# A change to a kernel

A Trainium2 kernel in Tile. Each change is traced through the code before it is run; then its result is given, and at the end why.

## The inputs

From the reference program:

~~~python
D_MODEL = 1024
BATCH = 1
SEQ = 256
DEPTH = 2
GRID_W = 64
CTX_LEN = 256
HEAD_DIM = 64
A_Q_HEADS = 6
A_KV_HEADS = 2
B_HEADS = 6
C_GROUPS = 4
C_WIDTH = C_GROUPS * HEAD_DIM
A_Q_W = A_Q_HEADS * HEAD_DIM
A_KV_W = A_KV_HEADS * HEAD_DIM
B_W = B_HEADS * HEAD_DIM
Q_W = A_Q_W + B_W
KV_W = 2 * A_KV_W + 2 * B_W
MIX_W = A_Q_W + B_W + C_WIDTH
PROJ_W = Q_W + KV_W + 3 * C_WIDTH
PROJ_SPLIT = (A_Q_W, Q_W, Q_W + KV_W, Q_W + KV_W + C_WIDTH, Q_W + KV_W + 2 * C_WIDTH)
KV_SPLIT = (A_KV_W, 2 * A_KV_W, 2 * A_KV_W + B_W)
Q_BLOCK = 128
WIN_R = 8
WIN_C = 16
ROPE_FREQS = HEAD_DIM // 4
ROPE_THETA = 10000.0
CONV_W = 3
FFN_DIM = 2816
N_MOD = 9
EPS = 1e-6
SSD_D_INNER = D_MODEL
SSD_HEADDIM = 64
SSD_HEADS = SSD_D_INNER // SSD_HEADDIM
SSD_GROUPS = 2
SSD_STATE = 128
SSD_CONV = 5
SSD_CHUNK = 128
MLSTM_D = D_MODEL
MLSTM_HEADS = 8
MLSTM_HEADDIM = MLSTM_D // MLSTM_HEADS
MLSTM_CHUNK = 128
GLA_HEADS = 4
GLA_DK = D_MODEL // 2
GLA_DV = D_MODEL
GLA_RANK = 16
GLA_TAU = 16.0
def setup_inputs(seed=0):
    out = dict(first_inputs(seed))
    for name, value in second_inputs(seed + 1).items():
        if name != "x":
            out[name + "_2"] = value
    return out
def setup_inputs(seed=0):
    import zlib
    import numpy as np
    out = dict(_drawn_inputs(seed))
    spreads = {}
    factors = {'qk_g': 7.938, 'rpb': 8.0, 'ab_ig_bias_2': 8.0}
    for name, (base, spread) in spreads.items():
        noise = np.random.default_rng([zlib.crc32(name.encode()), seed]).standard_normal(out[name].shape)
        drawn = base * np.exp(spread * noise) if base else spread * noise
        out[name] = jnp.asarray(drawn.astype(out[name].dtype))
    for name, factor in factors.items():
        out[name] = (out[name] * factor).astype(out[name].dtype)
    return out
~~~

## The kernel

This version passes the check below. Parts that the changes do not touch are left out, as marked.

~~~python
from contextlib import nullcontext
import concourse.bass as bass
from concourse import mybir
F32 = mybir.dt.float32
F32R = mybir.dt.float32r
ALU = mybir.AluOpType
ACTF = mybir.ActivationFunctionType
AXX = mybir.AxisListType.X
NFF = 22
NEG = -1.0e30
VEC = {}
_n = 0
# ... lines 13 to 22 left out
for _name, _w in (("id", 128), ("blk", 2), ("one", 1)):
# ... lines 24 to 40 left out
for _name, _w in (("gf", 128), ("gbk", 128), ("rs", 256), ("w2", 512)):
# ... lines 42 to 44 left out
TPB = 8
ADA = []
for _k in range(3):
    for _c in range(8):
        ADA += [_k * 24 + _c, _k * 24 + 8 + _c]
    ADA += [_k * 24 + 16 + _c for _c in range(8)]
class Weights:
    def __init__(self, B, src, nblocks):
        self.B, self.src, self.nb = B, src, nblocks
# ... lines 54 to 61 left out
    def _dma(self):
        nc = self.B.nc
        if self.dma_at < self.nb:
            with self.B.tc.high_priority():
                r = self.B.wraw.tile([128, TPB * 128], F32, tag="raw", name="raw")
                nc.sync.dma_start(out=r, in_=self.src[self.dma_at])
            self.raws[self.dma_at] = r
            self.dma_at += 1
    def _split(self, urgent=True):
        nc = self.B.nc
        b = self.split_at
        if b < self.nb:
            while self.dma_at <= b:
                self._dma()
            r = self.raws.pop(b)
            with self.B.tc.high_priority() if urgent else nullcontext():
                eng = nc.gpsimd if self.aside > 0 else nc.vector
                self.aside = max(0, self.aside - 1)
                b0, b1, pool = self.side
                w = 512 if b0 <= b < b1 else TPB * 128
                self.parts[b] = []
                for o in range(0, TPB * 128, w):
                    if w == 512:
                        hi, lo = self.B.parts(pool, 512, "ck", "ws")
# ... lines 86 to 88 left out
                    nc.scalar.activation(out=hi, in_=r[:, o:o + w], func=ACTF.Copy)
# ... lines 90 to 95 left out
            self.held = False
            self.aside = self.B.ASIDE
            while self.split_at <= min((self.pos - 1) // TPB + self.B.LOOK, self.nb - 1):
                self._split(False)
    def take(self, n=1):
        b, i = divmod(self.pos, TPB)
        assert i + n <= TPB
        if i == 0:
            while self.split_at <= min(b if self.held else b + self.B.LOOK, self.nb - 1):
                self._split()
            self.parts.pop(b - 1, None)
        self.pos += n
        hi, lo, j = self.parts[b][i]
        return hi[:, j * 128:(j + n) * 128], lo[:, j * 128:(j + n) * 128]
    def to(self, b):
        while self.split_at < min(b, self.nb):
# ... lines 112 to 117 stand in the diff
    def __init__(self, tc, A, nblocks, stop=None):
        self.tc, self.nc, self.A = tc, tc.nc, A
        self.nblocks = nblocks
        self.stop = stop
        self.evn = 0
        self.rn = {}
    def v(self, name, i=0, n=1):
        o = VEC[name][0] + i
        return self.vec[:, o:o + n]
    def mm3(self, ps, w, x, first, last):
        mm = self.nc.tensor.matmul
        mm(ps, w[0], x[0], start=first, stop=False)
        mm(ps, w[0], x[1], start=False, stop=False)
        mm(ps, w[1], x[0], start=False, stop=last)
    def mm3t(self, ps, x, w, first, last):
        mm = self.nc.tensor.matmul
        mm(ps, x[0], w[0], start=first, stop=False)
        mm(ps, x[0], w[1], start=False, stop=False)
        mm(ps, x[1], w[0], start=False, stop=last)
    def psum(self, name="mm"):
        return self.ps.tile([128, 512], F32, tag="mm", name=name)
    def psmall(self, name="sm"):
        return self.ps.tile([128, 512], F32, tag="sm", bufs=self.SMB, name=name)
    def act(self, out, in_, func=ACTF.Copy, **kw):
        self.nc.scalar.activation(out=out, in_=in_, func=func, **kw)
    def tt(self, out, a, b, op):
        self.nc.vector.tensor_tensor(out=out, in0=a, in1=b, op=op)
# ... lines 145 to 148 left out
    def ts(self, out, a, s1, s2, op0, op1=None):
        if op1 is None:
            self.nc.vector.tensor_scalar(out=out, in0=a, scalar1=s1, scalar2=None, op0=op0)
        else:
            self.nc.vector.tensor_scalar(out=out, in0=a, scalar1=s1, scalar2=s2, op0=op0, op1=op1)
    def cp(self, out, in_):
        self.nc.vector.tensor_copy(out=out, in_=in_)
    def parts(self, pool, w, tag, name, bufs=None):
        kw = {} if bufs is None else {"bufs": bufs}
        return (pool.tile([128, w], F32R, tag=tag, name=name + "h", **kw),
                pool.tile([128, w], F32R, tag=tag, name=name + "l", **kw))
    def split(self, pool, src, w, tag, name, bufs=None, hi="act", lo="dve"):
        p = self.parts(pool, w, tag, name, bufs)
        if hi == "act":
            self.act(p[0], src)
        else:
            self.cp(p[0], src)
        (self.tt if lo == "dve" else self.gt)(p[1], src, p[0].bitcast(F32), ALU.subtract)
        return p
    def evac(self, out, in_):
        self.evn += 1
        if self.evn % 2:
            self.act(out, in_)
        else:
            self.cp(out, in_)
    def rstd(self, src, n, shape, bias=None):
        t = self.sml.tile(shape, F32, tag="rs%d" % shape[1], bufs=4, name="rs")
        self.act(t, src, ACTF.Sqrt, scale=1.0 / n, bias=self.eps[:shape[0], :] if bias is None else bias)
        self.nc.vector.reciprocal(t, t)
        return t
    def preload(self, func, dep):
        t = self.sml.tile([128, 1], F32, tag="pl", name="pl")
        self.act(t, dep, func, scale=0.0, bias=self.eps)
    def sq(self, src, accum):
        j = self.tmp.tile([128, 512], F32, tag="jk", bufs=1, name="jk")
        w = src.shape[-1]
        self.act(j[:, :w], src, ACTF.Square, accum_out=accum)
    def rms_rows(self, halves, ss=None):
        if ss is None:
            ss = self.sml.tile([128, 2], F32, tag="ss2", bufs=8, name="ss")
            for i in range(2):
                self.sq(halves[i], ss[:, i:i + 1])
        b = self.sml.tile([128, 1], F32, tag="bi", bufs=8, name="bi")
        self.ts(b, ss[:, 0:1], 1.0 / 1024, 1e-6, ALU.mult, ALU.add)
        return self.rstd(ss[:, 1:2], 1024.0, [128, 1], bias=b)
    def wide(self, pool, name, bufs):
        if self.wp is not None:
            return self.wp.tile([128, 512], F32, tag="wd", bufs=4, name=name)
        return pool.tile([128, 512], F32, tag="ck", name=name)
# ... lines 198 to 200 left out
    def pre(self, pool, T, A, shift, by_half=False, need=None):
        nc = self.nc
        nt = T // 128
        hn = {}
        us = {}
        for ss in ((0,), (1,)) if by_half else (tuple(range(T // 256)),):
            for t in range(2 * ss[0], 2 * ss[-1] + 2):
                h = self.ht(t)
                r = self.rn.pop(t) if t in self.rn else self.rms_rows((h[:, 0:512], h[:, 512:1024]))
                hn[t] = [pool.tile([128, 512], F32, tag="hn", bufs=4, name="hn") if by_half else
                         self.wide(pool, "hn", 2 * nt) for i in range(2)]
# ... lines 212 to 214 left out
            for c in range(8):
# ... lines 216 to 233 left out
                self.cp(us[c][0][:, o], x[:, o])
                self.tt(us[c][1][:, o], x[:, o], us[c][0][:, o].bitcast(F32), ALU.subtract)
                yield us[c], o
    def pre1(self, pool, l, k, T, by_half=False, need=None):
        return self.pre(pool, T, lambda c, s: self.Am[l][:, k, c, s:s + 1],
                        lambda c, s: self.mod[l][:, k * 24 + c, s:s + 1], by_half, need)
    def pre2(self, pool, l, k):
        return self.pre(pool, 256, lambda c, s: self.v("ng2", (l * 4 + k) * 8 + c), None)
    def gain_rows(self, G, i):
        cols, ns = G
        g = self.tmp.tile([128, 2, 512], F32, tag="G", bufs=1, name="G")
        for s in range(ns):
            p = self.psmall("gr")
            for c in range(4):
                self.nc.tensor.transpose(p[:, c * 128:(c + 1) * 128],
                                         cols(i * 4 + c, s).to_broadcast([128, 128]), self.ident)
            self.evac(g[:, s, :], p)
        return g
    def gain1(self, l, k, T):
        return lambda c, s: self.Gm[l][:, k, c, s:s + 1], T // 256
    def gain2(self, l, k):
        return lambda c, s: self.v("ng2", (l * 4 + k) * 8 + c), 1
    def out_tile(self, pool, p, g, t, i, yg, ss):
        y = self.wide(pool, "yg", 8) if i == 0 else self.tmp.tile([128, 512], F32, tag="y2", bufs=2, name="y2")
        self.act(y, p, ACTF.Square, accum_out=ss[t][:, i:i + 1])
        self.tt(y, p, g[:, t // 2, :], ALU.mult)
        yg[t, i] = y
    def out_rest(self, yg, ss, t):
        r = self.rms_rows(None, ss[t])
        h = self.ht(t)
        for i in range(2):
            o = slice(i * 512, (i + 1) * 512)
            self.stt(h[:, o], yg[t, i], r, h[:, o], ALU.mult, ALU.add)
        self.rn[t] = self.rms_rows((h[:, 0:512], h[:, 512:1024]))
    def out_half(self, pool, ps, xs, i, G, yg, ss, first=0, tail=4):
        n = len(xs)
        m = tail * i
        for k in range(n - m):
            w = self.W.take(4)
            for t, p in enumerate(ps):
                self.mm3t(p, self.tok(xs[k], t), w, first + k == 0, k == n - 1)
        g = self.gain_rows(G, i)
        if i == 1:
            ws = [self.W.take(4) for _ in range(m - 2)]
# ... lines 278 to 280 left out
            ws += [self.W.take(4) for _ in range(2)]
        for t, p in enumerate(ps):
            if i == 1:
                for k in range(m):
                    self.mm3t(p, self.tok(xs[n - m + k], t), ws[k], first + n - m + k == 0, k == m - 1)
# ... lines 286 to 288 left out
    def new_ss(self, nt):
        return [self.sml.tile([128, 2], F32, tag="ssy", bufs=8, name="ssy") for _ in range(nt)]
    def tok(self, x, t):
        return (x[0][:, t * 128:(t + 1) * 128], x[1][:, t * 128:(t + 1) * 128])
    def out(self, pool, xs, T, G):
        nt = T // 128
        yg, ss = {}, self.new_ss(nt)
        tail = 4
        if pool is self.p1 and nt == 4:
            tail = 8
            end = self.W.pos // TPB + len(xs)
            self.W.side = (end - 4, end, pool)
        for i in range(2):
            self.out_half(pool, [self.psum("po") for _ in range(nt)], xs, i, G, yg, ss, 0, tail)
    def group(self, us, n, T, halves=False):
        ps = [self.psum("gp") for _ in range(n)]
        u, ws = [], []
        for m, (x, o) in enumerate(us):
# ... lines 307 to 309 left out
            if m < 8:
                if halves:
                    self.W.held = True
                u.append(x)
                ws.append([self.W.take() for _ in range(n)])
            for p, w in zip(ps, ws[c]):
                self.mm3(p[:, o], w, (x[0][:, o], x[1][:, o]), c == 0, c == 7)
        return ps, u
    def proj(self, u, T):
        p = self.psum("pj")
        for c in range(8):
            self.mm3(p[:, :T], self.W.take(), (u[c][0][:, :T], u[c][1][:, :T]), c == 0, c == 7)
        return p
    def proj_tm(self, u, nt):
        ps = [self.psum("tm") for _ in range(nt)]
        for c, x in enumerate(u):
            w = self.W.take(4)
# ... lines 327 to 333 stand in the diff
                return
# ... lines 335 to 367 stand in the diff
            if r == 0:
                self.ts(self.Am[l][:, kk, c, :], m[:, 1, :], 1.0, self.v("ng", (l * 6 + 2 * kk) * 8 + c), ALU.add,
                        ALU.mult)
            else:
                self.stt(self.Gm[l][:, kk, c:c + 2, :], m, 0.5 if kk != 1 else 1.0,
# ... lines 373 to 385 stand in the diff
                t = self.tmp.tile([128, 512], F32, tag="t", bufs=2, name="sg")
# ... lines 387 to 394 stand in the diff
            self.out(pool, s, T, G)
    def acst(self, name):
        o, w = ACST[name]
        return self.ac[:, o:o + w]
    def mcst(self, name):
        o, w = MCST[name]
        return self.mc[:, o:o + w]
    def gcst(self, name):
        o, w = GCST[name]
        return self.gc[:, o:o + w]
    def scores(self, pool, q, kz, t, bias):
# ... lines 406 to 438 stand in the diff
        nt = Tq // 128
        pool = self.p1
        if True:
            g8 = self.sml.tile([128, 1], F32, tag="g8", name="g8")
            self.ts(g8, self.v("qkg", 2 * l), 0.125, None, ALU.mult)
            kz = [[pool.tile([128, 512], F32, tag="ck", name="kz") for a in range(2)]
                  for i in range(3)]
            for i in range(3):
                for a in range(2):
                    nc.gpsimd.memset(kz[i][a][64 - 64 * a:128 - 64 * a, :], 0.0)
            gps, u = self.group(self.pre1(pool, l, 1, 512, True), 3, 512, True)
            for j in range(2):
                for a in range(2):
                    self.evac(kz[1 + j][a][64 * a:64 * a + 64, :], gps[1 + j][64 * a:64 * a + 64, :])
            self.ada(gap)
            vt = []
            for p in self.proj_tm(u, 4):
# ... lines 456 to 484 stand in the diff
            def half(T):
# ... lines 486 to 492 stand in the diff
                bt = [pool.tile([128, 384], F32, tag="ck", name="bt") for _ in range(2)]
                for a in range(2):
                    nc.scalar.dma_start(out=bt[a], in_=self.A["bias"][l, j, :, a])
                kb = kz[1 + j % 2]
                if j == 2:
                    p = yield from half(512)
                    for a in range(2):
                        self.evac(kb[a][64 * a:64 * a + 64, :], p[64 * a:64 * a + 64, :])
                    yield
                p = yield from half(Tq)
                qb = pool.tile([128, 512], F32, tag="ck", name="qb")
                self.act(qb[:, :Tq], p[:, :Tq], scale=0.125)
                heads[j] = qb, kb, bt
                yield
            def conv(j):
                p = yield from half(Tq)
                cx = pool.tile([128, 512], F32, tag="ck", name="cx")
                self.act(cx[:, :Tq], p[:, :Tq])
                yield
                p = yield from half(Tq)
                z = pool.tile([128, 512], F32, tag="ck", name="cz")
                self.tt(z[:, :Tq], cx[:, :Tq], p[:, :Tq], ALU.mult)
                wv = lambda i: self.v("cw", (l * 3 + i) * 2 + j)
                self.ts(cx[:, :Tq], z[:, :Tq], wv(1), None, ALU.mult)
                for o in range(0, Tq, 256):
                    self.stt(cx[:, o + 1:o + 256], z[:, o:o + 255], wv(0), cx[:, o + 1:o + 256], ALU.mult, ALU.add)
                    self.stt(cx[:, o:o + 255], z[:, o + 1:o + 256], wv(2), cx[:, o:o + 255], ALU.mult, ALU.add)
                yield
                p = yield from half(Tq)
                self.tt(cx[:, :Tq], cx[:, :Tq], p[:, :Tq], ALU.mult)
                oc.append(self.split(pool, cx[:, :Tq], Tq, "ck", "oc"))
                yield
            def all_of():
                yield from second(0)
                yield from second(1)
                yield from conv(0)
                yield from conv(1)
                while 0 not in done:
                    yield
                yield from second(2)
            others = all_of()
# ... lines 534 to 549 stand in the diff
                self.tt(t[:, 256:], p[:, :256], self.acst("sin"), ALU.mult)
                tt = self.tt if j < 2 else self.gt
                tt(t[:, :256], x[:, :256], self.acst("cos"), ALU.mult)
                tt(x[:, :256], t[:, :256], t[:, 256:], ALU.add)
# ... lines 554 to 572 stand in the diff
                        while j - 3 not in heads:
# ... lines 574 to 589 stand in the diff
            G = self.gain1(l, 1, Tq)
            self.out(pool, oh, Tq, G)
    def ffn2(self, l):
        with self.tc.tile_pool(name=f"f2_{l}", bufs=60) as pool:
            ps, u = self.group(self.pre2(pool, l, 2), 4, 256)
            s = []
            for m in range(NFF):
                cs = []
                for b in range(2):
                    p = ps[2 * m + b] if m < 2 else self.proj(u, 256)
                    c = pool.tile([128, 256], F32, tag="cv", bufs=6, name="cv")
                    ch = b * NFF + m
                    wv = lambda i: self.v("fcw", (l * 3 + i) * 44 + ch)
                    self.act(c, p[:, :256], ACTF.Identity, scale=wv(1), bias=self.v("fcb", l * 44 + ch))
                    self.stt(c[:, 1:], p[:, 0:255], wv(0), c[:, 1:], ALU.mult, ALU.add)
                    self.stt(c[:, 0:255], p[:, 1:256], wv(2), c[:, 0:255], ALU.mult, ALU.add)
                    cs.append(c)
                self.act(cs[0], cs[0], ACTF.Gelu_apprx_tanh)
                self.tt(cs[0], cs[0], cs[1], ALU.mult)
                s.append(self.split(pool, cs[0], 256, "ck", "s"))
            self.preload(ACTF.Sqrt, s[-1][0][:, 0:1].bitcast(F32))
            G = self.gain2(l, 3)
            self.out(pool, s, 256, G)
    def to_features(self, pool, tms, gain, c, out, nb):
        nc = self.nc
        p = self.psmall("tf")
        for t in range(2):
            nc.tensor.transpose(p[:, t * 128:(t + 1) * 128], tms[t], self.ident)
        x = self.tmp.tile([128, 512], F32, tag="t", bufs=2, name="tfx")
        self.act(x[:, :256], p[:, :256], scale=self.v(gain, c))
        out.append(self.split(pool, x[:, :256], 256, "ck", "mx", hi="dve"))
    def decay(self, pool, X, Y, mask):
        nc = self.nc
        p = self.psmall("dc")
        for i in range(4):
            nc.tensor.transpose(p[:, i * 128:(i + 1) * 128], X[:, i:i + 1].to_broadcast([128, 128]), self.ident)
        e = pool.tile([128, 4, 128], F32, tag="dec", bufs=6, name="dec")
        for i in range(4):
            self.stt(e[:, i, :], p[:, i * 128:(i + 1) * 128], Y[:, i:i + 1], mask, ALU.add, ALU.min)
        self.act(e, e, ACTF.Exp)
        return e
    def log1p_exp(self, x, shape):
        t = [self.sml.tile(shape, F32, tag="lp%d" % i, bufs=1, name="lp") for i in range(3)]
        self.stt(t[0], x, -1.0, x, ALU.mult, ALU.min)
        self.act(t[0], t[0], ACTF.Exp)
        self.ts(t[1], t[0], 1.0, None, ALU.add)
        self.act(t[2], t[1], ACTF.Ln)
        self.stt(t[1], t[1], -1.0, t[0], ALU.add, ALU.subtract)
        self.tt(t[2], t[2], t[1], ALU.subtract)
        return t[2]
    def mixer0(self):
        nc, tc = self.nc, self.tc
        MUL, ADD, SUB, MIN, MAX = ALU.mult, ALU.add, ALU.subtract, ALU.min, ALU.max
        with tc.tile_pool(name="mx0", bufs=1) as sp, tc.tile_pool(name="mck", bufs=32) as ck:
            self.wp = ck
            self.mc = sp.tile([128, NMCST], F32, name="mc")
            nc.scalar.dma_start(out=self.mc, in_=self.A["mcst"])
            small = lambda shape, name: sp.tile(shape, F32, tag=name, name=name)
            gps, u = self.group(self.pre2(ck, 0, 0), 4, 256)
            pd = self.psum("pd")
            w = [self.W.take() for _ in range(8)]
            G = small([128, 2, 64], "G")
# ... lines 652 to 655 left out
            self.tt(G, pd[:, :128].rearrange("p (t c) -> p t c", t=2),
                    self.v("r64", 0, 64).unsqueeze(1).to_broadcast([128, 2, 64]), ADD)
            X = small([128, 2, 48], "Xg")
            self.cp(X[:, :, 0:32], G[:, :, 0:32])
            self.cp(X[:, :, 32:48], G[:, :, 48:64])
# ... lines 661 to 664 left out
            self.ts(ldt.rearrange("p a b c -> p (a b c)"), dt.rearrange("p a b -> p (a b)"), 1e-37, None, MAX)
            self.act(ldt, ldt, ACTF.Ln)
            av = small([128, 32], "av")
            self.act(av, self.v("alog", 0, 32), ACTF.Exp)
# ... lines 669 to 674 left out
            pc = self.psmall("pc")
# ... lines 676 to 680 left out
            self.cp(cum.rearrange("p a b c -> p (a b c)"), pc[:, :96])
# ... lines 682 to 922 left out
                    s = self.tmp.tile([128, 512], F32, tag="jk", bufs=1, name="sqm")
# ... lines 924 to 932 left out
            po = {}
# ... lines 934 to 955 left out
            C1.append(sp.tile([128, 2, 8, 129], F32, tag="xc", name="C1"))
# ... lines 957 to 992 left out
    def mixer1(self):
        nc, tc = self.nc, self.tc
        MUL, ADD, SUB, MIN, MAX = ALU.mult, ALU.add, ALU.subtract, ALU.min, ALU.max
        with tc.tile_pool(name="mx1", bufs=1) as pool, tc.tile_pool(name="gck", bufs=32) as ck:
# ... lines 997 to 999 left out
            gps, u = self.group(self.pre2(ck, 1, 0), 4, 256)
# ... lines 1001 to 1027 left out
                    nc.vector.tensor_tensor_scan(view(x), self.gcst("rs"), view(e), 0.0, MUL, ADD)
# ... lines 1029 to 1080 left out
            def outs(h):
                for t in range(2):
                    p = self.psmall("go")
                    vt = vv[t][:, h * 256:(h + 1) * 256]
# ... lines 1085 to 1110 left out
            def norm(hh):
                r = self.rstd(ss[:, 4 * hh:4 * hh + 4], 256.0, [128, 4])
                self.ts(r, r, 0.5, None, MUL)
                for h in (2 * hh, 2 * hh + 1):
                    for t in range(2):
                        ov = oo[t][:, h * 256:(h + 1) * 256]
                        i = 2 * (h % 2) + t
                        self.stt(ov, ov, r[:, i:i + 1], sr[t][:, h * 256:(h + 1) * 256], MUL, MUL)
            def to_mix(hh):
                for c in range(4 * hh, 4 * hh + 4):
                    self.to_features(ck, [oo[t][:, c * 128:(c + 1) * 128] for t in range(2)], "cn", c, mix, 16)
            po = {}
            def w_out():
                for k in range(4):
                    for i in range(2):
                        w = self.W.take(4)
                        for t in range(2):
                            self.mm3t(po[t, i], self.tok(mix[k], t), w, k == 0, False)
                        yield
            wo = w_out()
            def more(n):
                for _ in range(n):
                    next(wo, None)
            pr_qk(0, gps[1:3])
            cumulate()
            pr_qk(1, (gps[3], None))
# ... lines 1137 to 1148 left out
            for _ in outs(0):
# ... lines 1150 to 1154 left out
            for _ in outs(1):
# ... lines 1156 to 1162 left out
            norm(0)
# ... lines 1164 to 1167 left out
            for t in range(2):
                for i in range(2):
                    po[t, i] = self.psum("po")
            for h in (2, 3):
                for _ in outs(h):
                    more(1)
            norm(1)
# ... lines 1175 to 1178 left out
            for i in range(2):
                self.out_half(pool, [po[0, i], po[1, i]], mix[4:], i, Gr, yg, ss2, 4)
        self.wp = None
    def run(self):
        nc, tc, A = self.nc, self.tc, self.A
        from contextlib import ExitStack
        with ExitStack() as es:
            ent = lambda **k: es.enter_context(tc.tile_pool(**k))
            const = ent(name="const", bufs=1)
            self.sml = ent(name="sml", bufs=2)
            self.wraw = ent(name="wraw", bufs=3)
            self.wsp = ent(name="wsp", bufs=3)
            self.tmp = ent(name="tmp", bufs=2)
            self.ps = ent(name="ps", bufs=self.MMB, space=bass.MemoryType.PSUM)
# ... lines 1193 to 1195 left out
            nc.scalar.dma_start(out=self.vec, in_=A["vec"])
            nc.scalar.dma_start(out=self.hl, in_=A["x"][:, 0:2])
            nc.scalar.dma_start(out=self.cst, in_=A["cst"])
            self.ident = self.cst[:, 0:128]
            self.blk = self.cst[:, 128:130]
            self.eps = const.tile([128, 1], F32, name="eps")
            nc.vector.memset(self.eps, 1e-6)
            self.hcw = const.tile([128, 72], F32, name="hcw")
            o = VEC["acw"][0]
            self.ts(self.hcw, self.vec[:, o:o + 72], 0.5, None, ALU.mult)
            self.W = Weights(self, A["w"], self.nblocks)
            with ExitStack() as e1:
                b1 = e1.enter_context(tc.tile_pool(name="b1", bufs=1))
                self.hc = b1.tile([128, 2, 1024], F32, name="hc")
                nc.scalar.dma_start(out=self.hc, in_=A["x"][:, 2:4])
                self.mod = [b1.tile([128, 72, 2], F32, name=f"mod{l}") for l in range(2)]
                self.Am = [b1.tile([128, 3, 8, 2], F32, name=f"Am{l}") for l in range(2)]
                self.Gm = [b1.tile([128, 3, 8, 2], F32, name=f"Gm{l}") for l in range(2)]
                self.cT = b1.tile([128, 8, 32], F32, name="cT")
# ... lines 1215 to 1235 stand in the diff
            if self.stop == "m0":
                return self.dump()
            self.ffn2(0)
            self.mixer1()
            if self.stop == "m1":
                return self.dump()
            self.ffn2(1)
            self.dump()
    def dump(self):
        for t in range(2):
            self.nc.sync.dma_start(out=self.A["out"][:, t], in_=self.hl[:, t])
def weight_tiles(np, I):
    out = []
    r = np.arange
    def tile(W, k, cols):
        out.append(W[k * 128:(k + 1) * 128, cols])
# ... lines 1252 to 1258 left out
    def mov(W, cols, ks=None):
        for k in range(W.shape[0] // 128) if ks is None else ks:
# ... lines 1261 to 1265 left out
    def ffn(wi, wo, n=4):
        F = wi.shape[1] // 2
        cols = [o + m * 128 + r(128) for m in range(F // 128) for o in (0, F)]
        group(wi, cols[:n])
        for c in cols[n:]:
            stat(wi, c)
        halves(wo)
    for l in range(2):
        ffn(I["ffn_wi"][l, 0], I["ffn_wo"][l, 0], 4 if l == 0 else 3)
        W = I["w_in"][l]
# ... lines 1276 to 1280 left out
        for j in (0, 1, None, 2):
            if j is None:
# ... lines 1283 to 1291 left out
        halves(I["w_o"][l][rows])
        ffn(I["ffn_wi"][l, 1], I["ffn_wo"][l, 1], 3 if l == 0 else 4)
    W = I["ab_w_in_2"][0]
# ... lines 1295 to 1306 left out
    W = I["ab_w_out_2"][0]
    mov(W, r(1024), range(12))
    halves(W, range(12, 16))
    ffn(I["ffn_w_up_2"][0], I["ffn_w_down_2"][0])
    W = I["c_w_in_2"][0]
# ... lines 1312 to 1316 left out
    mov(W, 1024 + r(512))
    for o in order[5:]:
        stat(W, o + r(128))
    for j in (2, 1, 3):
        mov(W, 1024 + j * 512 + r(512))
    W = I["c_w_out_2"][0]
    mov(W, r(1024), range(4))
    halves(W, range(4, 8))
    ffn(I["ffn_w_up_2"][1], I["ffn_w_down_2"][1])
    return out
def host_arrays(np, I):
    I = {k: np.asarray(v) for k, v in I.items()}
    f32 = np.float32
    tiles = weight_tiles(np, I)
    nb = -(-len(tiles) // TPB)
    w = np.zeros((nb, 128, TPB, 128), f32)
# ... lines 1333 to 1340 stand in the diff
    rep = lambda a: np.broadcast_to(np.asarray(a).reshape(1, -1), (128, np.asarray(a).size))
    V = {
        "ng": fm(I["norm_g"]), "bada": fm(I["b_ada"]), "cw": fm(I["conv_w"]),
        "qkg": np.concatenate([I["qk_g"].reshape(4, 64).T] * 2, 0),
        "ng2": fm(I["norm_g_2"]), "acw": fm(I["ab_conv_w_2"]), "acb": fm(I["ab_conv_b_2"]),
        "sn": fm(I["ab_ssd_norm_2"]), "mn": fm(I["ab_mlstm_norm_2"]), "gb": fm(I["c_gate_b_2"]),
        "cn": fm(I["c_norm_2"]), "fcw": fm(I["ffn_conv_w_2"]), "fcb": fm(I["ffn_conv_b_2"]),
        "r64": rep(np.concatenate([I["ab_dt_bias_2"].ravel(), I["ab_ig_bias_2"].ravel(), I["ab_fg_bias_2"].ravel()])),
        "alog": rep(I["ab_a_log_2"]), "dsk": rep(I["ab_d_skip_2"]),
        "c2": np.stack([I["c"].reshape(8, 128).T, I["c_ctx"].reshape(8, 128).T], 2).reshape(128, 16),
    }
    vec = np.zeros((128, NVEC), f32)
    for k, (o, n) in VEC.items():
        assert V[k].shape == (128, n), (k, V[k].shape, n)
        vec[:, o:o + n] = V[k]
    A["vec"] = vec
# ... lines 1357 to 1361 left out
    A["cst"] = cst
# ... lines 1363 to 1378 left out
    A["acst"] = ac
# ... lines 1380 to 1383 left out
    bias = np.zeros((2, 2, 64, 6, 6, 64), f32)
    for ri in range(2):
        for m in range(6):
            g = I["rpb"][:, :, (m - 2) - ri + 7][:, :, dc]
            g = np.where(inside, g, f32(NEG))
            bias[:, ri, :, :, m, :] = g.transpose(0, 2, 1, 3)
    A["bias"] = np.ascontiguousarray(bias.reshape(2, 128, 3, 2, 384).transpose(0, 2, 1, 3, 4))
# ... lines 1391 to 1396 left out
    A["mcst"] = mc
# ... lines 1398 to 1402 left out
    for d in range(2):
        gc[32 * d:32 * d + 16, 512:1024] = I["c_gate_w2_2"][0, d]
    A["gcst"] = gc
    return A, nb
def kernel(**inputs):
# ... lines 1408 to 1410 left out
    from concourse.bass_utils import run_bass_kernel_spmd as run
    arrays, nb = host_arrays(np, inputs)
    nc = bacc.Bacc("TRN2", target_bir_lowering=False, num_devices=1)
    A = {k: nc.dram_tensor(f"in_{k}", a.shape, F32, kind="ExternalInput").ap() for k, a in arrays.items()}
    A["out"] = nc.dram_tensor("out_0", (128, 2, 1024), F32, kind="ExternalOutput").ap()
    with tile.TileContext(nc) as tc:
        Builder(tc, A, nb, stop=globals().get("STOP")).run()
    r = run(nc, [{f"in_{k}": a for k, a in arrays.items()}], core_ids=[0])
    o = r.results[0]["out_0"]
    return np.ascontiguousarray(o.transpose(1, 0, 2).reshape(1, 256, 1024))
~~~

## The check

Each version is built for the chip and then run in the instruction-level simulator with its race detector on. The run must end, and the outputs must be finite and agree with the reference within bounds. A version can fail by a data race, a semaphore race, a deadlock, NaN or inf, wrong values, a read of memory that it has not written, or a refusal by the build. The simulator fills memory that was never written with NaN and refuses most reads of bytes that still belong to an earlier tile. Tile gives a tile its slot at its first write; tiles of one tag take their slots in the order in which the code first writes them, while other ready work may be reordered; a deadlock over slots is found when the kernel is built. The race detector takes semaphore waits and drains, with what follows from them, as order. Queue order serves between TensorE's matmuls and transposes, except in the row-tile case below; on another engine it does not order a compute instruction's write after an earlier compute instruction's read, whatever the distance. It also counts as data races, when nothing orders them, two engines on one PSUM bank and 32-partition quadrant, reads included; two matmuls from different row tiles of one tiling mode into one bank and quadrant; and two Pool instructions in which different Q7 cores both read or both write the same 16 partitions, the cores being counted from each operand's start partition. A wait on an engine's compute instruction covers its earlier compute instructions. Most reads of SBUF or PSUM bytes last written under another tensor's name are refused, padding included.

## Change 1, to the kernel above

~~~diff
--- before.py
+++ after.py
@@ -112,6 +112,9 @@
             self._split()
 class Builder:
     LOOK = 2
+    DEEP = 2
+    FILL = [2, 1] * 8 + [1] * 8
+    CUT = (1, 3, 5)
     ASIDE = 2
     MMB = 5
     SMB = 3
@@ -327,7 +330,53 @@
             for t in range(nt):
                 self.mm3t(ps[t], self.tok(x, t), w, c == 0, c == 7)
         return ps
-    def ada(self, n, pool=None):
+    def ada_pe(self, m):
+        nc = self.nc
+        p = self.psmall("adp")
+        src = self.A["wada0"][self.ada_at]
+        if self.ada_at % 2:
+            ws = [self.tmp.tile([128, 512], F32, tag="y2", bufs=2, name="adaw") for _ in range(2)]
+            w = self.tmp.tile([128, 2, 512], F32, tag="G", bufs=1, name="adaw")
+            ws += [w[:, 0], w[:, 1]]
+        else:
+            ws = [self.p1.tile([128, 512], F32, tag="hn", bufs=4, name="adaw") for _ in range(4)]
+        for i in range(0, 8, 2):
+            w = ws[i // 2].rearrange("p (k n) -> p k n", k=2)
+            nc.sync.dma_start(out=w, in_=src[:, i:i + 2])
+            for k in range(2):
+                g = (i + k) % 4
+                nc.tensor.matmul(p[32 * g:32 * g + 32, :256], self.cT[:, i + k, :], w[:, k, :],
+                                 start=i < 4, stop=i >= 4)
+        sb = self.tmp.tile([128, 512], F32, tag="t", bufs=2, name="adsb")
+        self.cp(sb[:, :256], p[:, :256])
+        p2 = self.psmall("adt")
+        for b in range(2):
+            nc.tensor.transpose(p2[:, b * 128:(b + 1) * 128], sb[:, b * 128:(b + 1) * 128], self.ident)
+        nc.vector.tensor_reduce(m, p2[:, :256].rearrange("p (b g s) -> p b s g", b=2, g=4)[:, :, 0:2, :],
+                                axis=AXX, op=ALU.add)
+    def c_rows(self):
+        for i in range(4):
+            p = self.psmall("cb")
+            for k in range(4):
+                self.nc.tensor.transpose(
+                    p[:, k * 128:(k + 1) * 128],
+                    self.cT[:, 4 * (i % 2) + k, i // 2:i // 2 + 1].to_broadcast([128, 128]), self.ident)
+            self.evac(self.cB[:, i // 2, (i % 2) * 512:(i % 2) * 512 + 512], p)
+    def ada_dve(self, m):
+        nc = self.nc
+        q = self.sml.tile([128, 2, 2, 2], F32, tag="adq", name="adq")
+        src = self.A["wada"][self.ada_at - 8]
+        for b in range(2):
+            for i in range(2):
+                w = self.p1.tile([128, 512], F32, tag="hn", bufs=4, name="adaw")
+                nc.sync.dma_start(out=w, in_=src[b, :, i * 512:(i + 1) * 512])
+                for s in range(2):
+                    x = self.adp.tile([128, 512], F32, tag="aj", bufs=1, name="aj")
+                    nc.vector.scalar_tensor_tensor(
+                        out=x, in0=w, scalar=1.0, in1=self.cB[:, s, i * 512:(i + 1) * 512], op0=ALU.mult,
+                        op1=ALU.mult, accum_out=q[:, i, b, s:s + 1])
+        self.tt(m, q[:, 0], q[:, 1], ALU.add)
+    def ada(self, n):
         nc = self.nc
         for _ in range(n):
             if self.ada_at >= 72:
@@ -335,33 +384,10 @@
             l, at = divmod(self.ada_at, 36)
             j = ADA[2 * at]
             dj = ADA[2 * at + 1] - j
-            p = self.psmall("adp")
-            for b in range(2):
-                src = self.A["wada"][2 * self.ada_at + b]
-                if pool is None:
-                    w = self.adp.tile([128, 8, 128], F32, tag="ada", name="adaw")
-                    nc.sync.dma_start(out=w, in_=src)
-                    w = [w[:, k, :] for k in range(8)]
-                else:
-                    w = []
-                    for i in range(2):
-                        x = pool.tile([128, 4, 128], F32, tag="hn", bufs=4, name="adaw")
-                        nc.sync.dma_start(out=x, in_=src[:, 4 * i:4 * i + 4])
-                        w += [x[:, k, :] for k in range(4)]
-                for k in range(8):
-                    g = k % 4
-                    nc.tensor.matmul(p[32 * g:32 * g + 32, b * 128:(b + 1) * 128], self.cT[:, k, :], w[k],
-                                     start=(k < 4), stop=(k >= 4))
+            m = self.mod[l][:, j:j + dj + 1:dj, :]
+            two = lambda name, i, d: self.v(name, i, d + 1)[:, ::d].unsqueeze(2).to_broadcast([128, 2, 2])
+            (self.ada_pe if self.ada_at < 8 else self.ada_dve)(m)
             self.ada_at += 1
-            sb = self.tmp.tile([128, 256], F32, tag="adsb", bufs=2, name="adsb")
-            self.cp(sb, p[:, :256])
-            p2 = self.psmall("adt")
-            for b in range(2):
-                nc.tensor.transpose(p2[:, b * 128:(b + 1) * 128], sb[:, b * 128:(b + 1) * 128], self.ident)
-            m = self.mod[l][:, j:j + dj + 1:dj, :]
-            nc.vector.tensor_reduce(m, p2[:, :256].rearrange("p (b g s) -> p b s g", b=2, g=4)[:, :, 0:2, :],
-                                    axis=AXX, op=ALU.add)
-            two = lambda name, i, d: self.v(name, i, d + 1)[:, ::d].unsqueeze(2).to_broadcast([128, 2, 2])
             self.tt(m, m, two("bada", l * 72 + j, dj), ALU.add)
             i, c = divmod(j, 8)
             kk, r = divmod(i, 3)
@@ -373,13 +399,14 @@
                          two("ng", (l * 6 + 2 * kk + 1) * 8 + c, 1), ALU.mult, ALU.mult)
     def ada_to(self, n):
         self.ada(max(0, n - self.ada_at))
-    def ffn1(self, l, j, T, gap=0, wi=0, end=0, NG=3, need=None):
+    def ffn1(self, l, j, T, wi=0, end=0, NG=3, need=None):
         k = 2 * j
         pool = self.p1
         if True:
             us = self.pre1(pool, l, k, T, T == 512 and NG == 3, need)
             ps, u = self.group(us, NG, T, T == 512 and NG == 3)
-            self.ada(gap)
+            if self.ada_at == 8:
+                self.c_rows()
             s = []
             for m in range(NFF):
                 pg, pu = [ps.pop(0) if ps else self.proj(u, T) for _ in range(2)]
@@ -387,8 +414,8 @@
                 self.act(t[:, :T], pg[:, :T], ACTF.Silu)
                 self.tt(t[:, :T], t[:, :T], pu[:, :T], ALU.mult)
                 s.append(self.split(pool, t[:, :T], T, "ck", "s"))
-                if m % 2 == 0:
-                    self.ada(wi)
+                if self.ada_at < end and (wi > 1 or m % 2 == 0):
+                    self.ada(1)
             self.preload(ACTF.Sqrt, s[-1][0][:, 0:1].bitcast(F32))
             self.ada_to(end)
             G = self.gain1(l, k, T)
@@ -406,33 +433,38 @@
         nc = self.nc
         nk, k0 = (512, 0) if t < 2 else (256, 256)
         r = []
+        sm = self.sml.tile([128, 2], F32, tag="smx", bufs=6, name="smx")
         for a in range(2):
             ps = self.psum("sc")
             nc.tensor.matmul(ps[:, :nk], q[:, t * 128:(t + 1) * 128], kz[a][:, k0:], start=True, stop=True)
             if bias is not None and t < 2:
                 self.tt(ps[:, :256], ps[:, :256], bias[a][:, 256 - 128 * (1 + t):512 - 128 * (1 + t)], ALU.add)
             mx = self.sml.tile([128, 1], F32, tag="mx", bufs=6, name="mx")
-            sm = self.sml.tile([128, 1], F32, tag="smx", bufs=6, name="smx")
             nc.vector.tensor_reduce(mx, ps[:, :nk], axis=AXX, op=ALU.max, negate=True)
             P = pool.tile([128, 512], F32, tag="ck", name="P")
-            self.act(P[:, :nk], ps[:, :nk], ACTF.Exp, bias=mx, accum_out=sm)
-            r.append((P, sm))
-        return r
-    def values(self, pool, r, vt, vc, t, o):
+            self.act(P[:, :nk], ps[:, :nk], ACTF.Exp, bias=mx, accum_out=sm[:, a:a + 1])
+            r.append(P)
+        return r, sm, nk // 128, k0 // 128
+    def values(self, pool, r, vt, vc, o):
         nc = self.nc
-        n, k0 = (4, 0) if t < 2 else (2, 2)
-        for a, (P, sm) in enumerate(r):
-            nc.vector.reciprocal(sm, sm)
+        r, sm, n, k0 = r
+        PT = []
+        for P in r:
             pt = self.psmall("pt")
             for kt in range(n):
                 nc.tensor.transpose(pt[:, kt * 128:(kt + 1) * 128], P[:, kt * 128:(kt + 1) * 128], self.ident)
-            PT = pool.tile([128, 512], F32, tag="ck", name="PT")
-            self.evac(PT[:, :n * 128], pt[:, :n * 128])
-            po = self.psmall("pv")
+            x = pool.tile([128, 512], F32, tag="ck", name="PT")
+            self.evac(x[:, :n * 128], pt[:, :n * 128])
+            PT.append(x)
+        nc.vector.reciprocal(sm, sm)
+        yield
+        po = self.psmall("pv")
+        for a, x in enumerate(PT):
             for kt in range(n):
-                nc.tensor.matmul(po[:, :128], PT[:, kt * 128:(kt + 1) * 128], vt[k0 + kt][:, vc:vc + 128],
-                                 start=kt == 0, stop=kt == n - 1)
-            self.ts(o[:, t * 128 + a * 64:t * 128 + a * 64 + 64], po[:, a * 64:a * 64 + 64], sm, None, ALU.mult)
+                nc.tensor.matmul(po[:, a * 64:a * 64 + 64], x[:, kt * 128:(kt + 1) * 128],
+                                 vt[k0 + kt][:, vc + a * 64:vc + a * 64 + 64], start=kt == 0, stop=kt == n - 1)
+        two = lambda x: x.rearrange("p (a b) -> p a b", a=2)
+        self.tt(two(o), two(po[:, :128]), sm.unsqueeze(2).to_broadcast([128, 2, 64]), ALU.mult)
     def attn(self, l, last, gap, end):
         nc, tc = self.nc, self.tc
         Tq = 256 if last else 512
@@ -456,29 +488,6 @@
                 t = pool.tile([128, 512], F32, tag="ck", name="vt")
                 self.evac(t, p)
                 vt.append(t)
-            qk = []
-            p1 = self.psmall("hs")
-            for j in range(4):
-                T = 512 if j == 0 else Tq
-                p = gps[0] if j == 0 else self.proj(u, T)
-                x = pool.tile([128, 512], F32, tag="ck", name="qk")
-                self.act(x[:, :T], p[:, :T])
-                s = self.tmp.tile([128, 512], F32, tag="jk", bufs=1, name="sqh")
-                self.act(s[:, :T], p[:, :T], ACTF.Square)
-                for t in range(T // 128):
-                    nc.tensor.matmul(p1[:, 8 * j + 2 * t:8 * j + 2 * t + 2], s[:, t * 128:(t + 1) * 128], self.blk,
-                                     start=True, stop=True)
-                qk.append((x, T))
-            if last:
-                r = self.sml.tile([128, 32], F32, tag="rs32", bufs=4, name="rs")
-                self.act(r[:, 0:8], p1[:, 0:8], ACTF.Sqrt, scale=1.0 / 64, bias=self.eps)
-                rv = r[:, 8:32].rearrange("p (j e) -> p j e", e=8)[:, :, 0:4]
-                self.act(rv, p1[:, 8:32].rearrange("p (j e) -> p j e", e=8)[:, :, 0:4], ACTF.Sqrt, scale=1.0 / 64,
-                         bias=self.eps)
-                nc.vector.reciprocal(r[:, 0:8], r[:, 0:8])
-                nc.vector.reciprocal(rv, rv)
-            else:
-                r = self.rstd(p1[:, :32], 64.0, [128, 32])
             heads = {}
             oc = []
             done = set()
@@ -486,7 +495,7 @@
                 p = self.psum("pj")
                 for c in range(8):
                     self.mm3(p[:, :T], self.W.take(), (u[c][0][:, :T], u[c][1][:, :T]), c == 0, c == 7)
-                    if c == 3:
+                    if c in self.CUT:
                         yield
                 return p
             def second(j):
@@ -534,16 +543,32 @@
             def fill(n):
                 for _ in range(n):
                     next(others, None)
-            fill(4)
-            for j, (x, T) in enumerate(qk):
+            qk = []
+            def sums(j):
+                T = 512 if j == 0 else Tq
+                p = gps[0] if j == 0 else self.proj(u, T)
+                x = pool.tile([128, 512], F32, tag="ck", name="qk")
+                self.act(x[:, :T], p[:, :T])
+                s = self.tmp.tile([128, 512], F32, tag="jk", bufs=1, name="sqh")
+                self.act(s[:, :T], p[:, :T], ACTF.Square)
+                n = 2 * (T // 128)
+                p1 = self.psmall("hs")
+                for t in range(T // 128):
+                    nc.tensor.matmul(p1[:, 2 * t:2 * t + 2], s[:, t * 128:(t + 1) * 128], self.blk,
+                                     start=True, stop=True)
+                qk.append((x, T, self.rstd(p1[:, :n], 64.0, [128, n])))
+            def norm(j):
+                x, T, r = qk[j]
                 n = T // 128
                 p2 = self.psmall("hb")
                 rr = self.tmp.tile([128, 512], F32, tag="t", bufs=2, name="rr")
                 self.cp(rr[:, :T].rearrange("p (a b) -> p a b", b=64),
-                        r[:, 8 * j:8 * j + 2 * n].unsqueeze(2).to_broadcast([128, 2 * n, 64]))
+                        r.unsqueeze(2).to_broadcast([128, 2 * n, 64]))
                 for t in range(n):
                     nc.tensor.transpose(p2[:, t * 128:(t + 1) * 128], rr[:, t * 128:(t + 1) * 128], self.ident)
                 self.stt(x[:, :T], x[:, :T], self.v("qkg", 2 * l + 1) if j == 0 else g8, p2[:, :T], ALU.mult, ALU.mult)
+            def rotate(j):
+                x = qk[j][0]
                 p = self.psmall("rot")
                 nc.tensor.matmul(p[:, :256], self.acst("perm"), x[:, :256], start=True, stop=True)
                 t = self.tmp.tile([128, 512], F32, tag="t", bufs=2, name="rt")
@@ -554,19 +579,35 @@
                 if j == 0:
                     for a in range(2):
                         self.act(kz[0][a][64 * a:64 * a + 64, :], x[64 * a:64 * a + 64, :])
+            sums(0)
+            sums(1)
+            norm(0)
+            sums(2)
+            norm(1)
+            rotate(0)
+            sums(3)
+            norm(2)
+            rotate(1)
+            fill(4)
+            norm(3)
+            rotate(2)
+            fill(4)
+            rotate(3)
             oh = []
             def finish(step, r):
                 j, t, vc, o = step
-                self.values(pool, r, vt, vc, t, o)
+                yield from self.values(pool, r, vt, vc, o[:, t * 128:(t + 1) * 128])
                 if t == nt - 1:
                     pf = self.psmall("pf")
                     for i in range(nt):
                         nc.tensor.transpose(pf[:, i * 128:(i + 1) * 128], o[:, i * 128:(i + 1) * 128], self.ident)
                     oh.append(self.split(pool, pf[:, :Tq], Tq, "ck", "o"))
-            before = None
-            for j in range(6):
-                o = pool.tile([128, 512], F32, tag="ck", name="ot")
-                for t in range(nt):
+            before = []
+            for i in range(6 * nt + self.DEEP):
+                if i < 6 * nt:
+                    j, t = divmod(i, nt)
+                    if t == 0:
+                        o = pool.tile([128, 512], F32, tag="ck", name="ot")
                     if j < 3:
                         q, k, bt, vc = qk[1 + j][0], kz[0], None, 0
                     else:
@@ -574,16 +615,20 @@
                             fill(1)
                         q, k, bt = heads[j - 3]
                         vc = 128 + 128 * (j - 3)
-                    s = self.scores(pool, q, k, t, bt)
+                    before.append(finish((j, t, vc, o), self.scores(pool, q, k, t, bt)))
                     if t == nt - 1:
                         done.add(j - 3)
-                    fill(4 // nt)
-                    if (j * nt + t) % 2 == 0 and self.ada_at < end:
-                        self.ada(1)
-                    if before is not None:
-                        finish(*before)
-                    before = (j, t, vc, o), s
-            finish(*before)
+                n = self.FILL[i * 24 // (6 * nt)] * 4 // nt if i < 6 * nt else 0
+                fill(n // 2)
+                if i % 2 == 0 and self.ada_at < end:
+                    self.ada(1)
+                if i >= self.DEEP:
+                    f = before.pop(0)
+                    next(f)
+                    fill(n - n // 2)
+                    next(f, None)
+                else:
+                    fill(n - n // 2)
             fill(99)
             oh = oc + oh
             self.ada_to(end)
@@ -1215,21 +1260,22 @@
                 nc.vector.memset(self.cT, 0.0)
                 cv = self.v("c2", 0, 16).rearrange("p (k s) -> p k s", s=2)
                 self.act(self.cT[:, :, 0:2], cv, ACTF.Silu)
+                self.cB = b1.tile([128, 2, 1024], F32, name="cB")
                 self.ac = b1.tile([128, NACST], F32, name="ac")
                 nc.scalar.dma_start(out=self.ac, in_=A["acst"])
                 self.ada_at = 0
                 self.p1 = e1.enter_context(tc.tile_pool(name="p1", bufs=54))
-                self.adp = e1.enter_context(tc.tile_pool(name="adp", bufs=2))
-                self.ffn1(0, 0, 512, 0, 1, 20, 4, lambda c: self.ada(1, self.p1 if c % 2 else None))
+                self.adp = e1.enter_context(tc.tile_pool(name="adp", bufs=1))
+                self.ffn1(0, 0, 512, 2, 30, 4, lambda c: self.ada(1))
                 if self.stop == "f0":
                     return self.dump()
-                self.attn(0, False, 0, 32)
+                self.attn(0, False, 0, 0)
                 if self.stop == "a0":
                     return self.dump()
-                self.ffn1(0, 1, 512, 4, 1, 50)
-                self.ffn1(1, 0, 512, 4, 1, 65)
-                self.attn(1, True, 4, 72)
-                self.ffn1(1, 1, 256, 0, 0, 72, 4)
+                self.ffn1(0, 1, 512, 2, 52)
+                self.ffn1(1, 0, 512, 2, 72)
+                self.attn(1, True, 0, 72)
+                self.ffn1(1, 1, 256, 0, 72, 4)
             if self.stop == "b1":
                 return self.dump()
             self.mixer0()
@@ -1333,8 +1379,11 @@
     for i, t in enumerate(tiles):
         w[i // TPB, :, i % TPB, :] = t
     A = {"w": w.reshape(nb, 128, TPB * 128)}
+    wa = I["w_ada"].reshape(2, 8, 128, 72, 128)[:, :, :, ADA]
+    A["wada0"] = np.ascontiguousarray(
+        wa[0, :, :, :16].reshape(8, 128, 8, 2, 128).transpose(2, 1, 0, 3, 4)).reshape(8, 128, 8, 256)
     A["wada"] = np.ascontiguousarray(
-        I["w_ada"].reshape(2, 8, 128, 72, 128).transpose(0, 3, 2, 1, 4)[:, ADA]).reshape(144, 128, 8, 128)
+        wa.transpose(0, 3, 4, 1, 2).reshape(72, 2, 128, 1024)[8:])
     fm = lambda a: np.asarray(a).reshape(-1, 128).T
     x = np.concatenate([I["x"][0], I["ctx"][0]], 0)
     A["x"] = np.ascontiguousarray(x.reshape(4, 128, 1024).transpose(1, 0, 2))
~~~

### Trace

1. Hunks, in order.
 - Class constants: `DEEP`, `FILL` (24 entries) and `CUT`.
 - `ada_pe`: PSUM tag `sm`, tags `hn`/`y2`/`G`/`t`, DRAM `wada0`.
 - `c_rows`: `sm` banks, writes `cB`.
 - `ada_dve`: tags `adq`, `hn`, `aj`, DRAM `wada`.
 - `ada`: dispatches on `ada_at < 8`; `m` moved up.
 - `ffn1`: `gap` dropped, `c_rows` at `ada_at == 8`, new condition on `ada(1)`.
 - `scores`/`values`: one `smx` [128,2], one `pv` bank, a generator with one yield.
 - `attn`: `sums`/`norm`/`rotate`, a pipeline of depth 2.
 - `run`: `cB`, `adp` bufs 1, new end counts.
 - Host: `wada0`, `wada`.

2. `ada_pe`, first trip (`ada_at=0`). Four `hn` tiles; `i=0`: DMA of `src[:, 0:2]`, [128,2,256], into a [128,512] tile viewed as k=2, which matches. Matmuls: chunks 0..3 go to quadrants 0..3 with `start=i < 4`, chunks 4..7 to the same quadrants with stop. Does one start clear another group's bits? The Trainium skill (PSUM) puts the zero region at bank × quadrants written, so each start clears only its own quadrant. K is 128 for all of them, so no differing row tiles. Odd trips use two `y2` tiles and both halves of `G`. `sb[:, :256]` is fully written before its transposes.

3. `wada0` on the host: `wa[0, :, :, :16]` is (8 k, 128, 16, 128); reshaped to (8,128,8,2,128) and transposed (2,1,0,3,4) it is (at, p, k, b, n), as the code reads it. `wada`: (0,3,4,1,2) gives (l, pair column, n, k, p), reshaped (72,2,128,1024), `[8:]`, indexed by `ada_at - 8`. Last trip 71-8=63 of 64 rows. In bounds.

4. `c_rows`: `i=0` transposes broadcast columns of chunks 0..3 at s=0 into `cB[:, 0, 0:512]`; `i=3` does chunks 4..7 at s=1 into `cB[:, 1, 512:1024]`. All 2048 columns are written before `ada_dve`, provided `ada_at` is 8 after the first group: the callback `lambda c: self.ada(1)` over `for c in range(8)` gives 8. The line that calls `need` is left out, but any other count would skip the filling of `cB`.

5. `ada_dve`: `q` gets i, b, s all eight values through `accum_out`; `self.tt(m, q[:, 0], q[:, 1], ALU.add)` is [128,2,2] on both sides. Both inputs start at partition 0, so the two-quadrant warning does not bite. `hn` tiles are read at once by two DVE instructions; `aj` with one slot is serialised by Tile.

6. Space: `cB` adds 8192 B; `adp` goes from 8192 to 2048 and `adsb` (2048 B) goes. Net 0, apart from tiny `sml` tiles (`rs32` out, `adq` in).

7. `scores`/`values`: `po` columns 0:64 for a=0 finish before the start of a=1. That start clears bits, not data, so the first product stays. `two(o)` and `two(po[:, :128])` are [128,2,64], and the selected columns of `vt` equal those kept before. `sm` has six slots and about three live.

8. Can the pipeline hang at build? Others: `second(0)` and `second(1)` give 4 yields each, two `conv` 12 each, `second(2)` 8: 40. Two `fill(4)` finish the first two; `FILL` over i=0..15 adds 24, making 32, the end of `conv(1)`. `done.add(0)` happens at i=15 (j=3, t=3) before the fill, so `second(2)` may start after it and `while j - 3 not in heads` at i=20 ends. For nt=2, n is 4 for i<8 and 2 after; `done` gets 0 at i=7. The generator always advances.

9. `ck` slots against 54, layer 0. i=11: kz 6, u 16, vt 4, qk 1, heads 6, oc 2, cx and z 2, oh 4, ot 2, P 6, PT 2 = 51. i=15: kz 4, u 16, vt 4, heads 4, oc 4, cx 1, oh 6, ot 1, P 6, PT 2 = 48. i=20: about 52. It fits, if the left-out `us` tiles are two per chunk. PSUM `mm`: one `pj` held over yields and two `sc`, of 5; `sm`: two `pt`, then `pv`, of 3.

10. `sums`/`norm`/`rotate`: every `norm(j)` follows `sums(j)` and every `rotate(j)` follows `norm(j)`; `kz[0]` is filled by `rotate(0)` before the first `scores`. Weight takes keep their order: projections 1, 2, 3, then the others.

11. The end counts. Who has written each `Am` column before its `pre`? `ADA` holds 24 entries, or 12 pairs, per `_k`: pairs 0-7 of a group are shift/scale for c=0..7, 8-11 the gates. For layer 0, k=2 the shift/scale pairs are 24..31. Pair 30: `j=54`, i=6, c=6, kk=2, r=0, writing `Am[0][:, 2, 6, :]`; pair 31 writes c=7.
 `ffn1(0, 0, 512, 2, 30, 4, ...)`: 8 in `pre`, then `if self.ada_at < end and (wi > 1 or m % 2 == 0)` on 22 trips: 8+22=30. `ada_to(30)` adds none.

12. `attn(0, False, 0, 0)`: `self.ada(gap)` with 0 does nothing; in the loop `self.ada_at < end` is 30 < 0, false; `self.ada_to(end)` is `max(0, 0-30)` = 0. Its own needs, pairs 12..23, are met. `ada_at` stays 30. The removed call had end 32, exactly the count needed next.

13. `ffn1(0, 1, 512, 2, 52)`: k=2, `need` None. `self.pre1(...)` runs inside `self.group(...)` before any `ada`. It uses `self.Am[l][:, k, c, s:s + 1]` and `self.mod[l][:, k * 24 + c, s:s + 1]` for c=0..7. For c=6 and 7, `Am[0][:, 2, 6..7]` and `mod[0][:, 54..55]` have had no write: pairs 30 and 31 come in the `m` loop afterwards. Tile orders a read after writes already traced, so these later writes are placed after the reads. Is there another writer? None of the printed lines memsets `mod` or `Am`. The reads meet never-written bytes in `b1`, NaN-filled.

14. Remaining places: `ffn1(0, 1)` reaches 52 (30+22); layer 1, k=0 needs 36..43, met. `ffn1(1, 0)` reaches 72 by 20 more trips. Only layer 0, k=2 is short.

15. Weighing: build-time checks, slots and PSUM use seem to hold. The shortfall of two pairs is certain on every schedule and would be met at the second `ffn1`. The forecast is a read of never-written columns of `Am[0]` and `mod[0]`; NaN in the activations would be its consequence.

Verdict before the run: it reads memory that it has not written, or goes out of bounds (chance of passing: 4 in 100).

### Result

The version read memory that it had not written, or went out of bounds.

~~~text
RuntimeError: Attempt to read data for sbuf tensor mod0_88 (id: 12) accessed memory that's uninitialized
~~~

## Trying a fix

Step 13 found this fault: `mod0` in the message is `mod[0]`, whose columns 54 and 55 `ffn1(0, 1, 512, 2, 52)` reads while `ada_at` is 30. Attention must supply pairs 30 and 31, so its end count of 0 becomes 32.

~~~diff
--- before.py
+++ after.py
@@ -1270,5 +1270,5 @@
                 if self.stop == "f0":
                     return self.dump()
-                self.attn(0, False, 0, 0)
+                self.attn(0, False, 0, 32)
                 if self.stop == "a0":
                     return self.dump()
~~~

The trips `i=0` and `i=2` of the attention loop now write pairs 30 and 31 before the second `ffn1`, which then goes from 32 to 52 in 20 trips. Later end counts stay met. The extra work uses `hn`, `aj` and `adq`, whose space is already reserved, and no `ck` slot. The main risk is a hidden fault in the depth-2 pipeline, most likely its tight count of about 52 of 54 slots. Chance of passing: 84 in 100.

The patched version passed the check.

The pass confirms that the end count was the only failing point, and the patched version was not run on a chip. The patch cures the fault and adds no wait beyond it. It gives up one part of the change: a first attention free of `ada` work. "Attention must supply" is false: an end of 32 in the first `ffn1` call is another place to mend, since `ada_to(end)` there would trace both pairs.

## Why change 1 failed

A read traced before any write of its bytes has no producer, because Tile orders conflicting accesses as the code traces them and places later writes after that read. Before the change, the first attention call carried the end count 32. Its loop took the counter from 20 to 32 on its 12 even trips, with `ada_to(end)` as a backstop, so all shift/scale pairs up to 31 were traced before the next `pre1`.

A chip would be harmed too (not run): the printed code writes those columns only after the activations have used them, so shift and scale for two of eight feature chunks would be whatever SBUF held.

The trace in hindsight. Steps 11 to 13 decided it. Recounted, these hold, as do the 40 yields and 24 fills of step 8 and the zero net space of step 6.

Step 9 is false in "ot 2" at i=11: `finish` for j=1, t=3 completes at i=9, and j=3 starts at i=12, so one `ot` is live. It is also false in "cx and z 2": by the end of i=11 the generator has advanced 8+18=26 times, `conv(1)` allocates its `z` only on advance 28, at i=12, and the last use of the `z` of `conv(0)` is traced long before. With both terms mended the sum is 49, not 51. Its "about 52" at i=20, which the forecast of the try took over, is given without terms and is too high: kz 2, u 16, vt 4, heads 3, oc 4, oh 8, ot 1, P 6 and PT 2 make 46. The two tiles per chunk in `u` rest on left-out lines. Step 4 rested on the left-out call of `need`.

The patched version keeps the pipeline, `ada_pe`, `c_rows` and `ada_dve` and passes the check, which settles slots and DRAM layout there. No second fault showed.

To carry over. When a change moves lazily traced producers between phases and alters their end counts, add up the counter at each phase's entry and compare it with the highest index that the phase reads before its own producers run.
